# A change to a kernel

A Trainium2 kernel in raw Bass. Each change is traced through the code before it is run; then its result is given, and at the end why.

## The inputs

From the reference program:

~~~python
D_MODEL = 1024
BATCH = 1
SEQ = 512
DEPTH = 2
D_MIX = 1024
DA_HEADS = 4
DA_HEAD_DIM = 64
DA_V_DIM = 2 * DA_HEAD_DIM
DA_QK = DA_HEADS * 2 * DA_HEAD_DIM
DA_WIDTH = DA_HEADS * DA_V_DIM
HG_HEADS = 4
HG_K_DIM = 128
HG_V_DIM = 128
HG_K = HG_HEADS * HG_K_DIM
HG_WIDTH = HG_HEADS * HG_V_DIM
IN_SIZES = (DA_QK, DA_QK, DA_WIDTH, HG_K, HG_K, HG_K, HG_WIDTH, HG_WIDTH)
D_IN = DA_QK * 2 + DA_WIDTH + HG_K * 3 + HG_WIDTH * 2
D_FF = 2816
CONV_WIDTH = 3
ROPE_THETA = 10000.0
Q_BLOCK = 128
CHUNK = 64
EPS = 1e-6
EXP_CLAMP = 30.0
kernel_name = "hybrid_diffattn_hgrn2_convglu_encoder"
_drawn_inputs = setup_inputs
def setup_inputs(seed: int = 0) -> dict:
    key = jax.random.key(seed)
    ks = jax.random.split(key, 24)
    f32 = jnp.float32
    nrm = lambda k, shape, scale: jax.random.normal(k, shape, f32) * scale
    gain = lambda k, shape: 1.0 + 0.02 * jax.random.normal(k, shape, f32)
    x = jax.random.normal(ks[0], (BATCH, SEQ, D_MODEL), f32)
    offsets = jax.random.randint(ks[1], (BATCH, 1), 0, 1024, dtype=jnp.int32)
    positions = (jnp.arange(SEQ, dtype=jnp.int32)[None, :] + offsets).astype(jnp.int32)
    return {
        "x": x,
        "positions": positions,
        "mix_norm_g": gain(ks[2], (DEPTH, D_MODEL)),
        "w_in": nrm(ks[3], (DEPTH, D_MODEL, D_IN), D_MODEL ** -0.5),
        "q_norm_g": gain(ks[4], (DEPTH, DA_HEAD_DIM)),
        "k_norm_g": gain(ks[5], (DEPTH, DA_HEAD_DIM)),
        "lam_q1": nrm(ks[6], (DEPTH, DA_HEAD_DIM), 0.1),
        "lam_k1": nrm(ks[7], (DEPTH, DA_HEAD_DIM), 0.1),
        "lam_q2": nrm(ks[8], (DEPTH, DA_HEAD_DIM), 0.1),
        "lam_k2": nrm(ks[9], (DEPTH, DA_HEAD_DIM), 0.1),
        "diff_out_g": gain(ks[10], (DEPTH, DA_V_DIM)),
        "hg_lb_logits": nrm(ks[11], (DEPTH, 2, HG_K), 0.5),
        "hg_out_g": gain(ks[12], (DEPTH, HG_V_DIM)),
        "w_out": nrm(ks[13], (DEPTH, D_MIX, D_MODEL), D_MIX ** -0.5),
        "ffn_norm_g": gain(ks[14], (DEPTH, D_MODEL)),
        "w_up": nrm(ks[15], (DEPTH, D_MODEL, 2 * D_FF), D_MODEL ** -0.5),
        "conv_w": nrm(ks[16], (DEPTH, CONV_WIDTH, 2 * D_FF), CONV_WIDTH ** -0.5),
        "conv_b": nrm(ks[17], (DEPTH, 2 * D_FF), 0.02),
        "w_down": nrm(ks[18], (DEPTH, D_FF, D_MODEL), D_FF ** -0.5),
    }
def setup_inputs(seed=0):
    import zlib
    import numpy as np
    out = dict(_drawn_inputs(seed))
    spreads = {}
    factors = {'q_norm_g': 4.876,
     'k_norm_g': 4.176,
     'lam_q2': 5.402,
     'diff_out_g': 3.582,
     'hg_out_g': 5.563,
     'ffn_norm_g': 2.987,
     'conv_b': 3.035}
    for name, (base, spread) in spreads.items():
        noise = np.random.default_rng([zlib.crc32(name.encode()), seed]).standard_normal(out[name].shape)
        drawn = base * np.exp(spread * noise) if base else spread * noise
        out[name] = __import__('jax').numpy.asarray(drawn.astype(out[name].dtype))
    for name, factor in factors.items():
        out[name] = (out[name] * factor).astype(out[name].dtype)
    return out
~~~

## The kernel

This version passes the check below. Parts that the changes do not touch are left out, as marked.

~~~python
from contextlib import ExitStack
import numpy as np
import concourse.bass as bass
from concourse import mybir
F32 = mybir.dt.float32
F32R = mybir.dt.float32r
I32 = mybir.dt.int32
U8 = mybir.dt.uint8
ALU = mybir.AluOpType
ACT = mybir.ActivationFunctionType
AX = mybir.AxisListType
P = 128
D = 1024
S = 512
DEPTH = 2
HEADS = 4
HD = 64
DFF = 2816
EPS = 1e-6
KT = D // P
TT = S // P
FT = DFF // P
UNIT = KT * P
N_IN, N_OUT, N_UP, N_DOWN = 32, 8, 2 * FT, FT
U_OUT = N_IN
U_UP = U_OUT + N_OUT
U_DOWN = U_UP + N_UP
UNITS = U_DOWN + N_DOWN
U_ZF, U_ZB, U_HQ, U_HI, U_DQ, U_DK, U_DV, U_HG = range(0, 32, 4)
LEVELS = 11
ITEMS = 2 * (LEVELS + 1)
STEPS = 16
HEAD_ORDER = [("hg", 0), ("hg", 1), ("da", 0), ("da", 1), ("hg", 2), ("hg", 3), ("da", 2), ("da", 3)]
AHEAD = 8
# ... lines 35 to 58 left out
ORDER = schedule()
C_IDENT = 0
C_MEAN_D = C_IDENT + P
C_MEAN_H = C_MEAN_D + P
C_ROT = C_MEAN_H + P
C_FREQ = C_ROT + P
C_LAM = C_FREQ + 1
C_OML = C_LAM + DEPTH
C_EPS = C_OML + DEPTH
C_LN8 = C_EPS + 1
NC = C_LN8 + 1
R_MIXG, R_FFNG, R_QG, R_KG, R_DAG, R_HGG = 0, 8, 16, 17, 18, 19
R_LAM = 20
R_CONV = 24
NR = R_CONV + 8 * (FT + 2)
class Chain:
    def __init__(self, eng, sem, base=0):
        self.eng, self.sem, self.base, self.n = eng, sem, base, 0
    def __call__(self, ins):
        ins.then_inc(self.sem, 1)
        self.n += 1
        self.eng.wait_ge(self.sem, self.base + self.n)
def build(nc, xT, wts, cst, msk, par, lbl, pos, outT):
    ctx = ExitStack()
    mix = ExitStack()
    ffn = ExitStack()
    def sb(name, shape, dt=F32, scope=ctx):
        return scope.enter_context(nc.sbuf_tensor(name, shape, dt))
    def sem(name):
        s = ctx.enter_context(nc.semaphore(name))
        layer_sems.append(s)
        return s
    layer_sems = []
    with ctx:
        x = sb("x", [P, KT, S])
        hH = sb("hH", [P, KT, S], F32R)
        hL = sb("hL", [P, KT, S], F32R)
        raw = sb("raw", [P, 2, UNIT])
        wH = sb("wH", [P, 2, UNIT], F32R)
        wL = sb("wL", [P, 2, UNIT], F32R)
        C = sb("C", [P, NC])
        M = sb("M", [P, 7 * P], U8)
        R = sb("R", [P, NR])
        rms = sb("rms", [P, S])
        sq = sb("sq", [P, 2, S])
# ... lines 104 to 113 left out
        bank = [ctx.enter_context(nc.psum_tensor(f"bank{i}", [P, S], F32)) for i in range(8)]
        KK = sb("KK", [P, 2, HEADS * S], F32, mix)
        QQ = sb("QQ", [P, 2, HEADS * S], F32, mix)
        T = sb("T", [P, 2, HEADS * S], F32, mix)
        A = sb("A", [P, 2, TT, S], F32, mix)
        HI = sb("HI", [P, TT, S], F32, mix)
        V = sb("V", [P, TT, S], F32, mix)
        QK = sb("QK", [P, 8, S], F32, mix)
        E = sb("E", [P, 2, S], F32, mix)
# ... lines 123 to 125 left out
        W = sb("W", [P, S], F32, mix)
# ... lines 127 to 141 left out
        par_in = sem("par_in")
        pos_in = sem("pos_in")
        raw_in = [sem("raw_in0"), sem("raw_in1")]
        w_high = sem("w_high")
        w_split = sem("w_split")
        w_used = sem("w_used")
# ... lines 148 to 151 left out
        x_upd = sem("x_upd")
        sq_ready = sem("sq_ready")
        sq_used = sem("sq_used")
        rms_ln = sem("rms_ln")
        rms_ready = sem("rms_ready")
        hH_ready = sem("hH_ready")
        hL_ready = sem("hL_ready")
# ... lines 159 to 205 left out
        wd_done = sem("wd_done")
        dve_own = sem("dve_own")
        dve_ffn = sem("dve_ffn")
        pre_in = ctx.enter_context(nc.semaphore("pre_in"))
        pre_dve = ctx.enter_context(nc.semaphore("pre_dve"))
        pre_act = ctx.enter_context(nc.semaphore("pre_act"))
        x_in = [ctx.enter_context(nc.semaphore(f"x_in{k}")) for k in range(KT)]
        out_done = ctx.enter_context(nc.semaphore("out_done"))
        def cst_at(c, n=P):
            return C[:, c:c + n]
        def blocks(v, h):
            return v.rearrange("p (n two h) -> p n two h", two=2, h=h)
        def head(t, plane, hd, i=0, n=TT):
            return t[:, plane, hd * S + i * P:hd * S + (i + n) * P]
        def diag(r):
            return bass.AP(tensor=A[:].tensor, offset=r * TT * S, ap=[[2 * TT * S, P], [S + P, TT], [1, P]])
        def gs(hd):
            return T[:, hd // 2, (hd % 2) * 2 * S + S:(hd % 2) * 2 * S + 2 * S]
        def totals(pair, h):
            if h == 1:
                return T[:, :, pair * 2 * S:(pair + 1) * 2 * S]
            if h == 2:
                return wT[:].rearrange("p a k q -> p a (k q)")
            at = pair * 2 * S + S - 4 * S // h
            return T[:, :, at:at + 2 * S // h]
        def token_head(u):
            if U_HI < u <= U_DQ:
                return u - 1 - U_HI
            if U_DV < u <= U_HG:
                return u - 1 - U_DV + 4
            return None
        def score_bank(a, c):
            return bank[(2 if a > AHEAD and a % 2 else 4) + c]
        def scores_after(n):
            return [a for a in ((n + 1,) if n < AHEAD else (n + 1, n + 2) if n == AHEAD else (n + 2,)) if a < STEPS]
        def crossing(t, hd, i, h, left, n=1):
            side = HEADS * S * (1 if left == 0 else -1)
            return bass.AP(tensor=t[:].tensor, offset=left * HEADS * S + hd * S + i * P,
                           ap=[[2 * HEADS * S, P], [2 * h, n * P // (2 * h)], [side + h, 2], [1, h]])
        def out_head(p):
            kind, hd = HEAD_ORDER[p]
            return head(QQ, 0, hd) if kind == "hg" else QK[:, hd, :]
        lraw, le, lp = sm[:, 0:2, :], sm[:, 2:4, :], sm[:, 4:6, :]
        lmax, lsum = sm[:, 6, :], sm[:, 7, :]
        msk32 = KK[:, 0, 0:7 * P].bitcast(I32)
        with nc.Block() as block:
            @block.sync
            def _(sp_):
                for k in range(KT):
                    sp_.dma_start(x[:, k, :], xT[:, k, :]).then_inc(x_in[k], 16)
                sp_.dma_start(msk32, msk).then_inc(pre_in, 16)
                sp_.wait_ge(pre_in, 48)
            @block.vector
            def _(dve):
                ch = Chain(dve, pre_dve)
                dve.wait_ge(pre_in, 48)
                ch(dve.tensor_copy(lmax, lraw[:, 0, :]))
                for l in range(1, DEPTH):
                    ch(dve.tensor_tensor(lmax, lmax, lraw[:, l, :], ALU.max))
                for l in range(DEPTH):
                    ch(dve.tensor_tensor(le[:, l, :], lraw[:, l, :], lmax, ALU.subtract))
                dve.wait_ge(pre_act, 1)
                ch(dve.tensor_copy(lsum, le[:, 0, :]))
                for l in range(1, DEPTH):
                    ch(dve.tensor_tensor(lsum, lsum, le[:, l, :], ALU.add))
                ch(dve.reciprocal(lsum, lsum))
                for l in range(DEPTH):
                    ch(dve.tensor_tensor(lp[:, l, :], le[:, l, :], lsum, ALU.mult))
                ch(dve.tensor_copy(lmax, lp[:, 0, :]))
                for l in range(DEPTH):
                    if l:
                        ch(dve.tensor_tensor(lmax, lmax, lp[:, l, :], ALU.add))
                    ch(dve.tensor_tensor(lball[:, l, :], lmax, lp[:, 0, :], ALU.subtract))
                    ch(dve.tensor_scalar(lball[:, l, :], lball[:, l, :], 0.0, 1.0 - 1e-4, ALU.max, ALU.min))
                ch(dve.tensor_copy(M[:], msk32))
            @block.scalar
            def _(act):
                act.dma_start(lraw, lbl).then_inc(pre_in, 16)
                act.dma_start(C[:], cst).then_inc(pre_in, 16)
                act.wait_ge(pre_dve, 2 * DEPTH)
                act.activation(le, le, ACT.Exp).then_inc(pre_act, 1)
        with nc.Fori(0, DEPTH) as layer:
            with nc.Block() as block:
                @block.sync
                def _(sp_):
                    sp_.dma_start(R[:], par[bass.ds(layer, 1)].rearrange("a p n -> (a p) n")).then_inc(par_in, 16)
                    def load(s, row):
                        sp_.dma_start(raw[:, s, :], wts[bass.ds(row, 1)].rearrange("a p n -> (a p) n"))\
                           .then_inc(raw_in[s], 16)
                    for s in range(2):
                        load(s, layer * UNITS + s)
                    sp_.dma_start(posi, pos).then_inc(pos_in, 16)
                    with sp_.Fori(1, UNITS // 2) as j:
                        for s in range(2):
                            row = layer * UNITS + j * 2 + s
                            sp_.wait_ge(w_split, j * 2 + s - 1)
                            load(s, row)
                @block.gpsimd
                def _(pool):
                    def split(u, s):
                        pool.wait_ge(w_high, u + 1)
                        pool.tensor_tensor(wL[:, s, :], raw[:, s, :], wH[:, s, :].bitcast(F32), ALU.subtract)\
                            .then_inc(w_split, 1)
                    def split_now(u):
                        if u < UNITS:
                            split(u, u % 2)
                    def grow(pair, lv):
                        h = 2 ** (lv - 1)
                        tot = totals(pair, h)
                        pool.wait_ge(lv_mm, 22 * pair + 2 * lv + 2)
                        pool.wait_ge(hg_q, 10 * pair + lv + 1)
                        if pair + lv > 1:
                            pool.wait_ge(hg_k, 8 * pair + lv - 1)
                        if lv == 2:
                            pool.wait_ge(tot_ready, 7 * pair + 1)
                        if 1 < h < 128:
                            for d in range(2):
                                w = tot[:, d, :].rearrange("p (n two) -> p n two", two=2)
                                nxt = pool.tensor_tensor(totals(pair, 2 * h)[:, d, :], w[:, :, 0], w[:, :, 1], ALU.mult)
                            nxt.then_inc(tot_ready, 1)
                        n = S // h
                        for half in range(2):
                            v = blocks(KK[:, half, pair * 2 * S:(pair + 1) * 2 * S], h)[:, :, half, :]
                            w = tot[:, half, :].rearrange("p (n two o) -> p n two o", two=2, o=1)[:, :, 1 - half, :]
                            last = pool.tensor_tensor(v, v, w.to_broadcast([P, n, h]), ALU.mult)
                        last.then_inc(hg_k, 1)
                    def square(p):
                        kind, hd = HEAD_ORDER[p]
                        pool.wait_ge(*((oh_ready, hd + 1) if kind == "hg" else (od_ready, hd + 1)))
                        if p >= 2:
                            pool.wait_ge(o_sum, p - 1)
                        pool.tensor_tensor(sq[:, p % 2, :], out_head(p), out_head(p), ALU.mult).then_inc(o_sq, 1)
                    def post(p):
                        t = tmp[:, p % 2, :]
                        pool.wait_ge(y_ready, p + 1)
                        pool.tensor_scalar(hH[:, p, :], t, 1.0, 1.0, ALU.mult, ALU.mult).then_inc(yH_ready, 1)
                        pool.wait_ge(yH_ready, p + 1)
                        pool.tensor_tensor(hL[:, p, :], t, hH[:, p, :].bitcast(F32), ALU.subtract).then_inc(yL_ready, 1)
                    for kind, n in ORDER:
                        if kind == "unit":
                            if n == 0:
                                split_now(0)
                                split_now(1)
                            split_now(n + 2)
                        elif kind == "item":
                            pair, lv = divmod(n, LEVELS + 1)
                            if 1 <= lv <= 8:
                                grow(pair, lv)
                            if n == ITEMS - 1:
                                square(0)
                                square(1)
                        elif kind == "post":
                            post(n)
                            if n + 2 < 8:
                                square(n + 2)
                    with pool.Fori(N_IN // 2 + 1, UNITS // 2) as j:
                        for s in range(2):
                            split(j * 2 + s, s)
                @block.tensor
                def _(pe):
                    def triple(out, s, a, rhs_h, rhs_l, first, last):
                        pe.matmul(out, wH[:, s, a:a + P], rhs_h, start=first, stop=False)
                        pe.matmul(out, wL[:, s, a:a + P], rhs_h, start=False, stop=False)
                        return pe.matmul(out, wH[:, s, a:a + P], rhs_l, start=False, stop=last)
                    def column(u, out, norm=None):
                        pe.wait_ge(w_split, u + 1)
                        for k in range(KT):
                            if norm is not None:
                                if norm and k == 0:
                                    pe.wait_ge(x_upd, 3)
                                pe.wait_ge(sq_ready, 8 * norm + k + 1)
                                pe.matmul(bank[2][:], cst_at(C_MEAN_D), sq[:, k % 2, :], start=k == 0,
                                          stop=k == KT - 1).then_inc(sq_used, 1)
                                pe.wait_ge(hL_ready, 8 * norm + k + 1)
                            m = triple(out, u % 2, k * P, hH[:, k, :], hL[:, k, :], k == 0, k == KT - 1)
                        m.then_inc(w_used, 1)
                    def unit(u):
                        if u >= 2:
                            pe.wait_ge(unit_ev, u - 1)
                        column(u, bank[u % 2][:], 0 if u == 0 else None)
                        if U_DQ < u <= U_DV:
                            aux(u - 1 - U_DQ)
                        if token_head(u) is not None:
                            to_tokens(token_head(u))
                    def aux(n):
                        pe.wait_ge(qk_sq, n + 1)
                        if n:
                            pe.wait_ge(qk_ln, n)
                            pe.wait_ge(rope_cr, n)
                        else:
                            pe.wait_ge(set_up, 2)
                            pe.wait_ge(tok_ev, 4)
                        pe.matmul(bank[6][:], cst_at(C_MEAN_H), sq[:, n % 2, :], start=True, stop=True)
                        pe.matmul(bank[7][:], rotg[:, n // 4, :], QK[:, n, :], start=True, stop=True).then_inc(qk_aux, 1)
# ... lines 400 to 473 left out
                    def turn(a):
                        if a == 0:
                            pe.wait_ge(tok_ev, 7)
                        else:
                            pe.wait_ge(wT_ready, a)
                        pe.wait_ge(w_ready, a + 1)
                        for k in range(TT):
                            m = pe.transpose(bank[6][:, k * P:k * P + P], W[:, k * P:k * P + P], cst_at(C_IDENT))
                        m.then_inc(tr_mm, 1)
# ... lines 483 to 493 left out
                    def post(p):
                        pe.wait_ge(o_sq, p + 1)
                        if p:
                            pe.wait_ge(o_ln, p)
                        else:
                            pe.wait_ge(unit_ev, N_IN)
                        pe.matmul(bank[1][:], cst_at(C_MEAN_D), sq[:, p % 2, :], start=True, stop=True).then_inc(o_sum, 1)
# ... lines 501 to 540 left out
                    def pair(i, q, first):
                        for c in range(2):
                            b = bank[2 * q + c]
                            if first:
                                if q == 0 and c == 1:
                                    pe.wait_ge(x_upd, 2)
                                if q == 1:
                                    pe.wait_ge(x_upd, 8)
                                    pe.wait_ge(rms_ln, 2)
                                column(U_UP + 2 * q + c, b[:], 1 if q == 0 and c == 0 else None)
                                continue
                            pe.wait_ge(w_split, i * 4 + (U_UP + 2 * q + c + 1))
                            pe.wait_ge(up_ev, i * 4 + (2 * (q - 2) + c + 1))
                            for k in range(KT):
                                m = triple(b[:], c, k * P, hH[:, k, :], hL[:, k, :], k == 0, k == KT - 1)
                            m.then_inc(w_used, 1)
# ... lines 557 to 561 left out
                    def down(k, s, gh, gl, first, last):
                        pe.wait_ge(w_split, k + (U_DOWN + 1))
                        pe.wait_ge(gL_ready, k + 1)
                        for n in range(KT):
                            m_ = n if last else (n + 4) % KT
                            if first and m_ == 0:
                                pe.wait_ge(up_ev, 2 * FT)
                            m = triple(bank[m_][:], s, m_ * P, gh, gl, first, last)
                            if last and m_ < KT - 1:
                                m.then_inc(wd_done, 1)
                        m.then_inc(w_used, 1)
                    for k in range(2):
                        down(k, k, gH[:, k * S:(k + 1) * S], gL[:, k * S:(k + 1) * S], k == 0, False)
# ... lines 575 to 581 left out
                def _(act):
                    eps = cst_at(C_EPS, 1)
                    def high(u, s, turn, first=False, looped=False):
                        act.wait_ge(raw_in[s], turn)
                        if not first:
                            act.wait_ge(w_used, u - 1)
                        if looped:
                            act.sem_inc(gate_w, 1)
                        act.activation(wH[:, s, :], raw[:, s, :], ACT.Copy).then_inc(w_high, 1)
                    def high_now(u):
                        high(u, u % 2, 16 * (u // 2 + 1), u < 2)
                    def prepare(n, col):
                        for k in range(KT):
                            if n:
                                act.wait_ge(x_upd, k + 1)
                                if k == KT - 1:
                                    act.wait_ge(w_used, U_UP)
                            else:
                                act.wait_ge(x_in[k], 16)
                                if k == 0:
                                    act.wait_ge(par_in, 16)
                            act.activation(hH[:, k, :], x[:, k, :], ACT.Identity,
                                           scale=R[:, col + k:col + k + 1]).then_inc(hH_ready, 1)
                            if k >= 2:
                                act.wait_ge(sq_used, 8 * n + k - 1)
                            act.activation(sq[:, k % 2, :], x[:, k, :], ACT.Square).then_inc(sq_ready, 1)
                            if n == 0 and k in (0, 4):
                                high_now(k // 4)
                            if n == 1 and k == 4:
                                high_now(U_UP + 1)
                        act.wait_ge(sq_used, 8 * n + 8)
                        act.activation(rms[:], bank[2][:], ACT.Ln, bias=eps).then_inc(rms_ln, 1)
                        act.wait_ge(rms_ln, n + 1)
                        act.activation(rms[:], rms[:], ACT.Exp, scale=-0.5).then_inc(rms_ready, 1)
                    def logs():
                        nc.scalar.preload_act_table_set("natural_log_exp_and_others")
                    logs()
                    prepare(0, R_MIXG)
                    act.wait_ge(lam_sum, 1)
                    act.activation(lamc[:, 2:4], bank[3][:, 0:2], ACT.Exp, scale=0.5 * D).then_inc(lam_exp, 1)
                    def rope_stats(n):
                        act.wait_ge(qk_aux, n + 1)
                        if n >= 2:
                            act.wait_ge(rope_done, n - 1)
                        r = rstd[:, n % 2, :]
                        act.activation(r, bank[6][:], ACT.Ln, bias=eps).then_inc(qk_ln, 1)
                        act.wait_ge(qk_ln, n + 1)
                        act.activation(r, r, ACT.Exp, scale=-0.5,
                                       bias=cst_at(C_LN8, 1) if n < 4 else 0.0).then_inc(qk_rstd, 1)
                    def tokens(n):
                        act.wait_ge(tok_tr, n + 1)
                        dst = HI if n < 4 else V
                        act.activation(dst[:, :, (n % 4) * P:(n % 4 + 1) * P],
                                       bank[6 + n % 2][:].rearrange("p (i c) -> p i c", i=TT), ACT.Copy)\
                            .then_inc(tok_ev, 1)
                    def unit(u):
# ... lines 638 to 642 left out
                        if u < U_HQ:
# ... lines 644 to 646 left out
                            act.activation(sp[:, u % 2, :], ev[:, u % 2, :], ACT.Sigmoid)
                            act.activation(sn[:, u % 2, :], ev[:, u % 2, :], ACT.Sigmoid, scale=-1.0).then_inc(z_sig, 1)
                        elif u == U_HI + 1:
                            act.wait_ge(angles, 1)
# ... lines 651 to 698 left out
                    def back(a):
                        act.wait_ge(tr_mm, a + 1)
                        if a == 0:
                            act.wait_ge(hg_q, 10 + 4)
                            act.wait_ge(hg_k, 8 + 2)
                            act.wait_ge(tot_ready, 7 + 2)
                        if a >= 2:
                            act.wait_ge(pv_mm, a - 1)
                        act.activation(wT[:, a % 2, :, :], bank[6][:].rearrange("p (k q) -> p k q", k=TT), ACT.Copy)\
                            .then_inc(wT_ready, 1)
                    def exponentials(a):
                        act.wait_ge(neg_max, a + 1)
                        if a == 0:
                            act.wait_ge(rope_cr, 8)
                        else:
                            act.wait_ge(w_ready, a)
                        for c in range(2):
                            e = act.activation(E[:, c, :], score_bank(a, c)[:], ACT.Exp,
                                               bias=sm[:, a, c:c + 1], accum_out=sm[:, a, 2 + c:3 + c])
                        e.then_inc(exps, 1)
                    def head_out(hd):
                        act.wait_ge(pv_mm, 4 * hd + 4)
                        act.activation(QK[:, hd, :], bank[7][:], ACT.Copy).then_inc(od_ready, 1)
                    def post(p):
                        act.wait_ge(o_sum, p + 1)
                        if p >= 2:
                            act.wait_ge(y_ready, p - 1)
                        r = rstd[:, p % 2, :]
                        act.activation(r, bank[1][:], ACT.Ln, bias=eps, scale=float(D // P)).then_inc(o_ln, 1)
                        act.wait_ge(o_ln, p + 1)
                        act.activation(r, r, ACT.Exp, scale=-0.5).then_inc(o_rstd, 1)
                    for kind, n in ORDER:
                        if kind == "unit":
# ... lines 732 to 748 left out
                            post(n)
                    for u in range(U_OUT, U_UP - 1):
                        high_now(u + 2)
                    prepare(1, R_FFNG)
                    def pair(i, q, first):
                        for c, dst in enumerate((ua, uv)):
                            u = U_UP + 2 * q + c + 2
                            if first:
                                high_now(u)
                            else:
                                high(i * 4 + u, c, i * 32 + 16 * (u // 2 + 1), looped=True)
                            if not first:
                                act.wait_ge(g_ready, i * 2 + (q - 1))
                            act.wait_ge(up_ev, i * 4 + (2 * q + c + 1))
                            act.activation(dst[:, q, :], uu[:, q, c, :], ACT.Identity, bias=cw[:, q, 4 * c + 3:4 * c + 4],
                                           scale=cw[:, q, 4 * c + 1:4 * c + 2]).then_inc(conv_init, 1)
                        act.wait_ge(conv_done, i * 4 + (2 * q + 1))
                        act.activation(ua[:, q, :], ua[:, q, :], ACT.Silu).then_inc(silu_done, 1)
                        act.wait_ge(g_ready, i * 2 + (q + 1))
                        act.sem_inc(gate_a, 1)
                        cols = gH[:, q * S:q * S + S] if first else gH[:, bass.ds(i * (2 * S) + q * S, S)]
                        act.activation(cols, gt[:, q, :], ACT.Copy).then_inc(gH_ready, 1)
                    for q in range(2):
                        pair(0, q, True)
# ... lines 773 to 775 left out
                    with act.Fori(U_DOWN // 2 + 1, UNITS // 2) as j:
                        for s in range(2):
                            high(j * 2 + s, s, j * 16 + 16, looped=True)
                @block.vector
                def _(dve):
                    ch = Chain(dve, dve_own)
                    def low(n, k, col):
                        dve.wait_ge(hH_ready, 8 * n + k + 1)
                        dve.scalar_tensor_tensor(hL[:, k, :], x[:, k, :], R[:, col + k:col + k + 1],
                                                 hH[:, k, :].bitcast(F32), ALU.mult, ALU.subtract).then_inc(hL_ready, 1)
                    dve.wait_ge(par_in, 16)
                    lv4 = R[:, R_LAM:R_LAM + 4].rearrange("p (a b) -> p a b", b=2)
                    dve.tensor_tensor(lamc[:, 0:2], lv4[:, :, 0], lv4[:, :, 1], ALU.mult).then_inc(set_up, 1)
                    for k in range(KT):
                        low(0, k, R_MIXG)
                    ch(dve.tensor_copy(lb[:], lball[:].rearrange("p l c -> p (l c)")[:, bass.ds(layer * 8, 8)]))
                    ch(dve.tensor_scalar(omlb[:], lb[:], -1.0, 1.0, ALU.mult, ALU.add))
                    ch(dve.tensor_copy(lamc[:, 4:5], C[:, bass.ds(layer + C_LAM, 1)]))
# ... lines 794 to 798 left out
                    def rotary(part):
                        TWO_PI = 2 * np.pi
# ... lines 801 to 803 left out
                        BIG = float(1.5 * 2 ** 23)
                        PI = float(np.nextafter(np.float32(np.pi), np.float32(0)))
# ... lines 806 to 860 left out
                    def forget(n):
# ... lines 862 to 869 left out
                        ch(dve.tensor_scalar(f, f, 1.0, None, ALU.min))
                        dve.tensor_scalar(head(KK, d, hd), s_n, omlb[:, n:n + 1], None, ALU.mult).then_inc(z_done, 1)
                    def prep(pair):
                        cols = slice(pair * 2 * S, (pair + 1) * 2 * S)
                        if pair:
                            dve.wait_ge(lv_mm, 2 * 7 + 2)
                        dve.wait_ge(z_done, 8)
                        ch(dve.tensor_tensor(kx[:].rearrange("p a t -> p (a t)"), KK[:, 0, cols], KK[:, 1, cols], ALU.add))
                        dve.wait_ge(unit_ev, U_HQ + 2 * pair + 2)
                        dve.tensor_tensor(QQ[:, 0, cols], QQ[:, 1, cols], T[:, 1, cols], ALU.mult).then_inc(hg_q, 1)
                    def item(n):
# ... lines 881 to 883 left out
                            dve.wait_ge(hg_q, 10 * pair + 1)
                            dve.wait_ge(lv_mm, 22 * pair + 2)
                            dve.tensor_tensor(QQ[:, 1, cols], QQ[:, 1, cols], T[:, 0, cols], ALU.mult).then_inc(hg_q, 1)
                        if 1 <= lv <= 7:
                            m = M[:, (lv - 1) * P:lv * P].rearrange("p (o t) -> p o t", o=1).to_broadcast([P, TT, P])
                            for r in range(2):
                                dve.wait_ge(lv_mm, 22 * pair + 2 * lv + r + 1)
# ... lines 891 to 914 left out
                    def row_max(a):
                        dve.wait_ge(sc_mm, a + 1)
                        for c in range(2):
                            m = dve.tensor_reduce(sm[:, a, c:c + 1], score_bank(a, c)[:], axis=AX.X, op=ALU.max, negate=True)
                        m.then_inc(neg_max, 1)
                    def combine(a):
                        dve.wait_ge(exps, a + 1)
                        ch(dve.reciprocal(sm[:, a, 4:6], sm[:, a, 2:4]))
                        ch(dve.tensor_tensor(sm[:, a, 6:7], sm[:, a, 5:6], lamc[:, 7:8], ALU.mult))
                        ch(dve.tensor_scalar(E[:, 0, :], E[:, 0, :], sm[:, a, 4:5], None, ALU.mult))
                        if a:
                            dve.wait_ge(tr_mm, a)
                        dve.scalar_tensor_tensor(W[:], E[:, 1, :], sm[:, a, 6:7], E[:, 0, :], ALU.mult, ALU.add)\
                           .then_inc(w_ready, 1)
                    def post(p):
                        kind, hd = HEAD_ORDER[p]
                        dve.wait_ge(o_rstd, p + 1)
                        if p >= 2:
                            dve.wait_ge(yL_ready, p - 1)
                        t = tmp[:, p % 2, :]
                        if kind == "hg":
                            ch(dve.scalar_tensor_tensor(t, out_head(p), R[:, R_HGG:R_HGG + 1], rstd[:, p % 2, :],
                                                        ALU.mult, ALU.mult))
                            dve.wait_ge(gs_done, hd + 1)
                            dve.tensor_tensor(t, t, gs(hd), ALU.mult).then_inc(y_ready, 1)
                        else:
                            dve.scalar_tensor_tensor(t, out_head(p), dag[:, 0:1], rstd[:, p % 2, :],
                                                     ALU.mult, ALU.mult).then_inc(y_ready, 1)
# ... lines 943 to 967 left out
                    for m_ in range(KT):
                        if m_ < KT - 1:
                            dve.wait_ge(wo_done, m_ + 1)
                        else:
                            dve.wait_ge(w_used, U_UP)
                        dve.tensor_tensor(x[:, m_, :], x[:, m_, :], bank[m_][:], ALU.add).then_inc(x_upd, 1)
                        if m_ >= 1:
                            low(1, m_ - 1, R_FFNG)
                    low(1, KT - 1, R_FFNG)
                    for q in range(2):
                        ch(dve.tensor_copy(cw[:, q, :], R[:, R_CONV + 8 * q:R_CONV + 8 * q + 8]))
                    dve.wait_ge(rms_ready, 2)
                    def pair(i, q, first, own):
                        for c in range(2):
                            dve.wait_ge(w_used, i * 4 + (U_UP + 2 * q + c + 1))
                            dve.tensor_tensor(uu[:, q, c, :], bank[2 * q + c][:], rms[:], ALU.mult).then_inc(up_ev, 1)
                        for c, dst in enumerate((ua, uv)):
                            w = lambda n: cw[:, q, 4 * c + n:4 * c + n + 1]
                            dve.wait_ge(conv_init, i * 4 + (2 * q + c + 1))
                            own(dve.scalar_tensor_tensor(dst[:, q, 1:S], uu[:, q, c, 0:S - 1], w(0), dst[:, q, 1:S],
                                                         ALU.mult, ALU.add))
                            dve.scalar_tensor_tensor(dst[:, q, 0:S - 1], uu[:, q, c, 1:S], w(2), dst[:, q, 0:S - 1],
                                                     ALU.mult, ALU.add).then_inc(conv_done, 1)
                        dve.wait_ge(silu_done, i * 2 + (q + 1))
                        dve.wait_ge(conv_done, i * 4 + (2 * q + 2))
                        dve.tensor_tensor(gt[:, q, :], ua[:, q, :], uv[:, q, :], ALU.mult).then_inc(g_ready, 1)
                        dve.wait_ge(gH_ready, i * 2 + (q + 1))
                        at = slice(q * S, q * S + S) if first else bass.ds(i * (2 * S) + q * S, S)
                        dve.tensor_tensor(gL[:, at], gt[:, q, :], gH[:, at].bitcast(F32), ALU.subtract)\
                           .then_inc(gL_ready, 1)
                        dve.wait_ge(gL_ready, i * 2 + (q + 1))
                        at = R_CONV + 8 * (q + 2)
                        nxt = R[:, at:at + 8] if first else R[:, bass.ds(i * 16 + at, 8)]
                        own(dve.tensor_copy(cw[:, q, :], nxt))
# ... lines 1002 to 1009 left out
                    for m_ in range(KT):
                        if m_ < KT - 1:
                            dve.wait_ge(wd_done, m_ + 1)
                        else:
                            dve.wait_ge(w_used, UNITS)
                        dve.tensor_tensor(x[:, m_, :], x[:, m_, :], bank[m_][:], ALU.add).then_inc(x_upd, 1)
            with nc.Block() as block:
                @block.sync
                def _(sp_):
                    for s in layer_sems:
                        sp_.sem_clear(s)
        with nc.Block() as block:
            @block.sync
            def _(sp_):
                sp_.dma_start(outT, x[:]).then_inc(out_done, 16)
                sp_.wait_ge(out_done, 16)
def constants():
    c = np.zeros((P, NC), np.float32)
# ... lines 1028 to 1046 left out
def masks():
    i = np.arange(P)
    return np.concatenate([((i[:, None] // h) ^ 1) == i[None, :] // h for h in 2 ** np.arange(7)], axis=1)\
        .astype(np.int32)
def columns(w):
    d, r, n = w.shape
    return w.reshape(d, KT, P, n // P, P).transpose(0, 3, 2, 1, 4).reshape(d, n // P, P, KT * P)
def kernel(**inputs):
# ... lines 1055 to 1061 left out
    w_down = g["w_down"].reshape(DEPTH, FT, P, UNIT)
    wts = np.concatenate([columns(part[n]) for n in (4, 5, 3, 6, 0, 1, 2, 7)] + [w_out, w_up, w_down],
                         axis=1).reshape(DEPTH * UNITS, P, UNIT)
    par = np.zeros((DEPTH, P, NR), np.float32)
    par[:, :, R_MIXG:R_MIXG + 8] = g["mix_norm_g"].reshape(DEPTH, KT, P).transpose(0, 2, 1)
    par[:, :, R_FFNG:R_FFNG + 8] = g["ffn_norm_g"].reshape(DEPTH, KT, P).transpose(0, 2, 1)
    for col, name in ((R_QG, "q_norm_g"), (R_KG, "k_norm_g"), (R_LAM, "lam_q1"), (R_LAM + 1, "lam_k1"),
                      (R_LAM + 2, "lam_q2"), (R_LAM + 3, "lam_k2")):
        par[:, :, col] = np.concatenate([g[name], g[name]], axis=1)
    par[:, :, R_DAG] = g["diff_out_g"]
    par[:, :, R_HGG] = g["hg_out_g"]
    conv = np.concatenate([g["conv_w"], g["conv_b"][:, None]], axis=1)
    conv = conv.reshape(DEPTH, 4, 2, FT, P).transpose(0, 4, 3, 2, 1)
    par[:, :, R_CONV:R_CONV + 8 * FT] = conv.reshape(DEPTH, P, 8 * FT)
    lbl = np.ascontiguousarray(g["hg_lb_logits"].reshape(DEPTH, 8, P).transpose(2, 0, 1))
    pos = np.ascontiguousarray(np.broadcast_to(g["positions"].reshape(1, S), (P, S)))
    xT = np.ascontiguousarray(g["x"].reshape(S, KT, P).transpose(2, 1, 0))
    arrays = {"xT": xT, "wts": wts, "cst": constants(), "msk": masks(), "par": par, "lbl": lbl, "pos": pos}
    nc = bacc.Bacc("TRN2", target_bir_lowering=False, num_devices=1)
    aps = {k: nc.dram_tensor(k, a.shape, mybir.dt.from_np(a.dtype), kind="ExternalInput").ap() for k, a in arrays.items()}
    out = nc.dram_tensor("outT", (P, KT, S), F32, kind="ExternalOutput").ap()
# ... lines 1083 to 1087 left out
~~~

## The check

Each version is built for the chip and then run in the instruction-level simulator with its race detector on. The run must end, and the outputs must be finite and agree with the reference within bounds. A version can fail by a data race, a semaphore race, a deadlock, NaN or inf, wrong values, a read of memory that it has not written, or a refusal by the build. The simulator fills memory that was never written with NaN and refuses most reads of bytes that still belong to an earlier tile.

## Change 1, to the kernel above

~~~diff
--- before.py
+++ after.py
@@ -206,7 +206,9 @@
         wd_done = sem("wd_done")
         dve_own = sem("dve_own")
         dve_ffn = sem("dve_ffn")
-        pre_in = ctx.enter_context(nc.semaphore("pre_in"))
+        cst_in = ctx.enter_context(nc.semaphore("cst_in"))
+        bounds_in = ctx.enter_context(nc.semaphore("bounds_in"))
+        masks_in = ctx.enter_context(nc.semaphore("masks_in"))
         pre_dve = ctx.enter_context(nc.semaphore("pre_dve"))
         pre_act = ctx.enter_context(nc.semaphore("pre_act"))
         x_in = [ctx.enter_context(nc.semaphore(f"x_in{k}")) for k in range(KT)]
@@ -245,20 +247,32 @@
         def out_head(p):
             kind, hd = HEAD_ORDER[p]
             return head(QQ, 0, hd) if kind == "hg" else QK[:, hd, :]
+        def next_high(act, k, n):
+            act.activation(hH[:, k, :], x[:, k, :], ACT.Identity, scale=R[:, R_MIXG + k:R_MIXG + k + 1])\
+               .then_inc(hH_ready, 1)
+        def low(dve, k, n, col):
+            dve.wait_ge(hH_ready, 8 * n + k + 1)
+            dve.scalar_tensor_tensor(hL[:, k, :], x[:, k, :], R[:, col + k:col + k + 1], hH[:, k, :].bitcast(F32),
+                                     ALU.mult, ALU.subtract).then_inc(hL_ready, 1)
+        def load_params(sp_, row):
+            sp_.dma_start(R[:], par[row].rearrange("a p n -> (a p) n")).then_inc(par_in, 16)
         lraw, le, lp = sm[:, 0:2, :], sm[:, 2:4, :], sm[:, 4:6, :]
         lmax, lsum = sm[:, 6, :], sm[:, 7, :]
-        msk32 = KK[:, 0, 0:7 * P].bitcast(I32)
         with nc.Block() as block:
             @block.sync
             def _(sp_):
+                load_params(sp_, slice(0, 1))
                 for k in range(KT):
                     sp_.dma_start(x[:, k, :], xT[:, k, :]).then_inc(x_in[k], 16)
-                sp_.dma_start(msk32, msk).then_inc(pre_in, 16)
-                sp_.wait_ge(pre_in, 48)
+                sp_.wait_ge(cst_in, 16)
+            @block.gpsimd
+            def _(pool):
+                pool.wait_ge(w_high, 1)
+                pool.tensor_tensor(wL[:, 0, :], raw[:, 0, :], wH[:, 0, :].bitcast(F32), ALU.subtract).then_inc(w_split, 1)
             @block.vector
             def _(dve):
                 ch = Chain(dve, pre_dve)
-                dve.wait_ge(pre_in, 48)
+                dve.wait_ge(bounds_in, 16)
                 ch(dve.tensor_copy(lmax, lraw[:, 0, :]))
                 for l in range(1, DEPTH):
                     ch(dve.tensor_tensor(lmax, lmax, lraw[:, l, :], ALU.max))
@@ -277,29 +291,41 @@
                         ch(dve.tensor_tensor(lmax, lmax, lp[:, l, :], ALU.add))
                     ch(dve.tensor_tensor(lball[:, l, :], lmax, lp[:, 0, :], ALU.subtract))
                     ch(dve.tensor_scalar(lball[:, l, :], lball[:, l, :], 0.0, 1.0 - 1e-4, ALU.max, ALU.min))
-                ch(dve.tensor_copy(M[:], msk32))
+                for k in range(KT):
+                    low(dve, k, 0, R_MIXG)
             @block.scalar
             def _(act):
-                act.dma_start(lraw, lbl).then_inc(pre_in, 16)
-                act.dma_start(C[:], cst).then_inc(pre_in, 16)
+                act.dma_start(lraw, lbl).then_inc(bounds_in, 16)
+                for s in range(2):
+                    act.dma_start(raw[:, s, :], wts[s]).then_inc(raw_in[s], 16)
+                act.dma_start(C[:], cst).then_inc(cst_in, 16)
+                act.dma_start(M[:].bitcast(I32), msk).then_inc(masks_in, 16)
                 act.wait_ge(pre_dve, 2 * DEPTH)
                 act.activation(le, le, ACT.Exp).then_inc(pre_act, 1)
+                act.wait_ge(raw_in[0], 16)
+                act.activation(wH[:, 0, :], raw[:, 0, :], ACT.Copy).then_inc(w_high, 1)
+                act.wait_ge(par_in, 16)
+                for k in range(KT):
+                    act.wait_ge(x_in[k], 16)
+                    next_high(act, k, 0)
         with nc.Fori(0, DEPTH) as layer:
             with nc.Block() as block:
                 @block.sync
                 def _(sp_):
-                    sp_.dma_start(R[:], par[bass.ds(layer, 1)].rearrange("a p n -> (a p) n")).then_inc(par_in, 16)
                     def load(s, row):
                         sp_.dma_start(raw[:, s, :], wts[bass.ds(row, 1)].rearrange("a p n -> (a p) n"))\
                            .then_inc(raw_in[s], 16)
-                    for s in range(2):
-                        load(s, layer * UNITS + s)
                     sp_.dma_start(posi, pos).then_inc(pos_in, 16)
-                    with sp_.Fori(1, UNITS // 2) as j:
+                    with sp_.Fori(1, UNITS // 2 + 1) as j:
                         for s in range(2):
                             row = layer * UNITS + j * 2 + s
                             sp_.wait_ge(w_split, j * 2 + s - 1)
                             load(s, row)
+                    sp_.wait_ge(dve_ffn, 3 * FT)
+                    load_params(sp_, bass.ds(layer + 1, 1))
+                    for s in range(2):
+                        sp_.wait_ge(raw_in[s], 16 * (UNITS // 2 + 1))
+                    sp_.wait_ge(par_in, 32)
                 @block.gpsimd
                 def _(pool):
                     def split(u, s):
@@ -344,7 +370,6 @@
                     for kind, n in ORDER:
                         if kind == "unit":
                             if n == 0:
-                                split_now(0)
                                 split_now(1)
                             split_now(n + 2)
                         elif kind == "item":
@@ -361,6 +386,7 @@
                     with pool.Fori(N_IN // 2 + 1, UNITS // 2) as j:
                         for s in range(2):
                             split(j * 2 + s, s)
+                    split(UNITS, 0)
                 @block.tensor
                 def _(pe):
                     def triple(out, s, a, rhs_h, rhs_l, first, last):
@@ -590,25 +616,11 @@
                         act.activation(wH[:, s, :], raw[:, s, :], ACT.Copy).then_inc(w_high, 1)
                     def high_now(u):
                         high(u, u % 2, 16 * (u // 2 + 1), u < 2)
-                    def prepare(n, col):
-                        for k in range(KT):
-                            if n:
-                                act.wait_ge(x_upd, k + 1)
-                                if k == KT - 1:
-                                    act.wait_ge(w_used, U_UP)
-                            else:
-                                act.wait_ge(x_in[k], 16)
-                                if k == 0:
-                                    act.wait_ge(par_in, 16)
-                            act.activation(hH[:, k, :], x[:, k, :], ACT.Identity,
-                                           scale=R[:, col + k:col + k + 1]).then_inc(hH_ready, 1)
-                            if k >= 2:
-                                act.wait_ge(sq_used, 8 * n + k - 1)
-                            act.activation(sq[:, k % 2, :], x[:, k, :], ACT.Square).then_inc(sq_ready, 1)
-                            if n == 0 and k in (0, 4):
-                                high_now(k // 4)
-                            if n == 1 and k == 4:
-                                high_now(U_UP + 1)
+                    def square(n, k):
+                        if k >= 2:
+                            act.wait_ge(sq_used, 8 * n + k - 1)
+                        act.activation(sq[:, k % 2, :], x[:, k, :], ACT.Square).then_inc(sq_ready, 1)
+                    def root(n):
                         act.wait_ge(sq_used, 8 * n + 8)
                         act.activation(rms[:], bank[2][:], ACT.Ln, bias=eps).then_inc(rms_ln, 1)
                         act.wait_ge(rms_ln, n + 1)
@@ -616,7 +628,11 @@
                     def logs():
                         nc.scalar.preload_act_table_set("natural_log_exp_and_others")
                     logs()
-                    prepare(0, R_MIXG)
+                    for k in range(KT):
+                        square(0, k)
+                        if k == 1:
+                            high_now(1)
+                    root(0)
                     act.wait_ge(lam_sum, 1)
                     act.activation(lamc[:, 2:4], bank[3][:, 0:2], ACT.Exp, scale=0.5 * D).then_inc(lam_exp, 1)
                     def rope_stats(n):
@@ -749,7 +765,16 @@
                             post(n)
                     for u in range(U_OUT, U_UP - 1):
                         high_now(u + 2)
-                    prepare(1, R_FFNG)
+                    for k in range(KT):
+                        act.wait_ge(x_upd, k + 1)
+                        if k == KT - 1:
+                            act.wait_ge(w_used, U_UP)
+                        act.activation(hH[:, k, :], x[:, k, :], ACT.Identity,
+                                       scale=R[:, R_FFNG + k:R_FFNG + k + 1]).then_inc(hH_ready, 1)
+                        square(1, k)
+                        if k == 4:
+                            high_now(U_UP + 1)
+                    root(1)
                     def pair(i, q, first):
                         for c, dst in enumerate((ua, uv)):
                             u = U_UP + 2 * q + c + 2
@@ -776,18 +801,16 @@
                     with act.Fori(U_DOWN // 2 + 1, UNITS // 2) as j:
                         for s in range(2):
                             high(j * 2 + s, s, j * 16 + 16, looped=True)
+                    high_now(UNITS)
+                    act.wait_ge(par_in, 32)
+                    for k in range(KT):
+                        act.wait_ge(x_upd, KT + k + 1)
+                        next_high(act, k, 2)
                 @block.vector
                 def _(dve):
                     ch = Chain(dve, dve_own)
-                    def low(n, k, col):
-                        dve.wait_ge(hH_ready, 8 * n + k + 1)
-                        dve.scalar_tensor_tensor(hL[:, k, :], x[:, k, :], R[:, col + k:col + k + 1],
-                                                 hH[:, k, :].bitcast(F32), ALU.mult, ALU.subtract).then_inc(hL_ready, 1)
-                    dve.wait_ge(par_in, 16)
                     lv4 = R[:, R_LAM:R_LAM + 4].rearrange("p (a b) -> p a b", b=2)
                     dve.tensor_tensor(lamc[:, 0:2], lv4[:, :, 0], lv4[:, :, 1], ALU.mult).then_inc(set_up, 1)
-                    for k in range(KT):
-                        low(0, k, R_MIXG)
                     ch(dve.tensor_copy(lb[:], lball[:].rearrange("p l c -> p (l c)")[:, bass.ds(layer * 8, 8)]))
                     ch(dve.tensor_scalar(omlb[:], lb[:], -1.0, 1.0, ALU.mult, ALU.add))
                     ch(dve.tensor_copy(lamc[:, 4:5], C[:, bass.ds(layer + C_LAM, 1)]))
@@ -884,6 +907,8 @@
                             dve.wait_ge(hg_q, 10 * pair + 1)
                             dve.wait_ge(lv_mm, 22 * pair + 2)
                             dve.tensor_tensor(QQ[:, 1, cols], QQ[:, 1, cols], T[:, 0, cols], ALU.mult).then_inc(hg_q, 1)
+                        if n == 1:
+                            dve.wait_ge(masks_in, 16)
                         if 1 <= lv <= 7:
                             m = M[:, (lv - 1) * P:lv * P].rearrange("p (o t) -> p o t", o=1).to_broadcast([P, TT, P])
                             for r in range(2):
@@ -972,8 +997,8 @@
                             dve.wait_ge(w_used, U_UP)
                         dve.tensor_tensor(x[:, m_, :], x[:, m_, :], bank[m_][:], ALU.add).then_inc(x_upd, 1)
                         if m_ >= 1:
-                            low(1, m_ - 1, R_FFNG)
-                    low(1, KT - 1, R_FFNG)
+                            low(dve, m_ - 1, 1, R_FFNG)
+                    low(dve, KT - 1, 1, R_FFNG)
                     for q in range(2):
                         ch(dve.tensor_copy(cw[:, q, :], R[:, R_CONV + 8 * q:R_CONV + 8 * q + 8]))
                     dve.wait_ge(rms_ready, 2)
@@ -1013,11 +1038,17 @@
                         else:
                             dve.wait_ge(w_used, UNITS)
                         dve.tensor_tensor(x[:, m_, :], x[:, m_, :], bank[m_][:], ALU.add).then_inc(x_upd, 1)
+                        if m_ >= 1:
+                            low(dve, m_ - 1, 2, R_MIXG)
+                    low(dve, KT - 1, 2, R_MIXG)
             with nc.Block() as block:
                 @block.sync
                 def _(sp_):
                     for s in layer_sems:
                         sp_.sem_clear(s)
+                    for s, n in ((par_in, 16), (raw_in[0], 16), (raw_in[1], 16), (w_high, 1), (w_split, 1),
+                                 (hH_ready, KT), (hL_ready, KT)):
+                        sp_.sem_inc(s, n)
         with nc.Block() as block:
             @block.sync
             def _(sp_):
@@ -1047,7 +1078,7 @@
 def masks():
     i = np.arange(P)
     return np.concatenate([((i[:, None] // h) ^ 1) == i[None, :] // h for h in 2 ** np.arange(7)], axis=1)\
-        .astype(np.int32)
+        .astype(np.uint8).view(np.int32)
 def columns(w):
     d, r, n = w.shape
     return w.reshape(d, KT, P, n // P, P).transpose(0, 3, 2, 1, 4).reshape(d, n // P, P, KT * P)
@@ -1062,17 +1093,18 @@
     w_down = g["w_down"].reshape(DEPTH, FT, P, UNIT)
     wts = np.concatenate([columns(part[n]) for n in (4, 5, 3, 6, 0, 1, 2, 7)] + [w_out, w_up, w_down],
                          axis=1).reshape(DEPTH * UNITS, P, UNIT)
-    par = np.zeros((DEPTH, P, NR), np.float32)
-    par[:, :, R_MIXG:R_MIXG + 8] = g["mix_norm_g"].reshape(DEPTH, KT, P).transpose(0, 2, 1)
-    par[:, :, R_FFNG:R_FFNG + 8] = g["ffn_norm_g"].reshape(DEPTH, KT, P).transpose(0, 2, 1)
+    wts = np.concatenate([wts, np.zeros((2, P, UNIT), np.float32)])
+    par = np.zeros((DEPTH + 1, P, NR), np.float32)
+    par[:DEPTH, :, R_MIXG:R_MIXG + 8] = g["mix_norm_g"].reshape(DEPTH, KT, P).transpose(0, 2, 1)
+    par[:DEPTH, :, R_FFNG:R_FFNG + 8] = g["ffn_norm_g"].reshape(DEPTH, KT, P).transpose(0, 2, 1)
     for col, name in ((R_QG, "q_norm_g"), (R_KG, "k_norm_g"), (R_LAM, "lam_q1"), (R_LAM + 1, "lam_k1"),
                       (R_LAM + 2, "lam_q2"), (R_LAM + 3, "lam_k2")):
-        par[:, :, col] = np.concatenate([g[name], g[name]], axis=1)
-    par[:, :, R_DAG] = g["diff_out_g"]
-    par[:, :, R_HGG] = g["hg_out_g"]
+        par[:DEPTH, :, col] = np.concatenate([g[name], g[name]], axis=1)
+    par[:DEPTH, :, R_DAG] = g["diff_out_g"]
+    par[:DEPTH, :, R_HGG] = g["hg_out_g"]
     conv = np.concatenate([g["conv_w"], g["conv_b"][:, None]], axis=1)
     conv = conv.reshape(DEPTH, 4, 2, FT, P).transpose(0, 4, 3, 2, 1)
-    par[:, :, R_CONV:R_CONV + 8 * FT] = conv.reshape(DEPTH, P, 8 * FT)
+    par[:DEPTH, :, R_CONV:R_CONV + 8 * FT] = conv.reshape(DEPTH, P, 8 * FT)
     lbl = np.ascontiguousarray(g["hg_lb_logits"].reshape(DEPTH, 8, P).transpose(2, 0, 1))
     pos = np.ascontiguousarray(np.broadcast_to(g["positions"].reshape(1, S), (P, S)))
     xT = np.ascontiguousarray(g["x"].reshape(S, KT, P).transpose(2, 1, 0))
~~~

### Trace

1. The diff in order.
 - Semaphores: `pre_in` is replaced by `cst_in`, `bounds_in` and `masks_in`, all outside `layer_sems`.
 - Helpers `next_high`, `low` and `load_params` move to the top; alias `msk32` of `KK` goes.
 - Preamble: SP loads `R` row 0 and `x`; ACT loads `lraw`, `raw[0..1]`, `C` and `M`, then makes `wH` slot 0 and `hH`; Pool makes `wL` slot 0; DVE makes `hL`.
 - Layer SP: the first two loads go, the loop runs to `UNITS // 2 + 1`, then come an `R` load for layer+1 and three waits.
 - Pool: `split_now(0)` goes and `split(UNITS, 0)` comes.
 - ACT: `prepare` becomes `square`, `root` and loops; the tail makes unit 106's high part and `next_high`.
 - DVE: the `par_in` wait and first lows go, a `masks_in` wait comes, and tail lows come.
 - Clear block: seven `sem_inc`s.
 - Host: masks packed as bytes, two zero rows in `wts`, one in `par`.

2. Masks. `.astype(np.uint8).view(np.int32)` turns [128, 896] bytes into [128, 224] words. `M` is [P, 896] U8, so `M[:].bitcast(I32)` is also [P, 224], and the DMA does not cast. The array is C-contiguous, so the view is legal. Each preceding allocation printed has a row that is a multiple of 4 bytes. Who reads `M` before it lands? The printed reader is in `item` under `1 <= lv <= 7`, first at n=1, and `if n == 1: dve.wait_ge(masks_in, 16)` stands just before it. Part of `item` is left out. The semaphore is never cleared, so layer 1's wait holds too.

3. Preamble order. DVE starts after `bounds_in` 16. Its chain counts 1 + 1 + 2 = 4 before the Exp, matching `pre_dve` 2*DEPTH = 4. ACT then waits `raw_in[0]` 16, `par_in` 16 and each `x_in[k]` before `next_high`. DVE `low` reads `R` and `x` without its own DMA wait; its `hH_ready` k+1 comes from ACT after both DMAs, which orders it. Pool waits `w_high` 1, which follows the load of `raw[0]`. `C` is awaited by SP before the block ends. For `raw[1]`, `high_now(1)` waits `raw_in[1]` 16. ACT's operand forms are those the old `prepare` used.

4. Weight ring. UNITS = 32 + 8 + 44 + 22 = 106. The SP loop has j = 1..53.
 - j=1: unit 2 waits `w_split` 1, already met by the preamble; unit 3 waits 2, given by `split_now(1)`.
 - j=30: units 60 and 61 wait 59 and 60, so splits 58 and 59 have read their slots.
 - j=53: unit 106 waits 105, and unit 107 waits 106.
 Pool gives 1 + 105 + 1 = 107. `raw_in[s]` ends at 16 + 53*16 = 864, equal to the new SP wait 16*54. The largest row is 106 + 107 = 213, within the 214 rows of the padded `wts`.

5. Could unit 106 overwrite `wH` or `wL` slot 0 while unit 104 uses it? `high_now(106)` waits `raw_in[0]` 864 and `w_used` 105, which means units 0..104 have finished their matmuls. Those matmuls waited for split 104, so Pool's read of `wH` is over too. `split(106)` follows `w_high` 107, hence the same fact. Unit 107's high part is made in the next layer by `high_now(1)`, after the block boundary has ended unit 105. The suspicion closes.

6. Reload of `R`. SP waits `dve_ffn` 3*FT = 66. Each `pair` calls `own` three times: two convolution steps and one copy of `cw`. The pairs number 2 + 10*2 = 22, giving 66 if all use `dve_ffn`. The lines that choose `own` are left out, so this count is not fully printed; if the first two pairs used the other chain, 60 would be reached and SP would stall. The printed lines give no sign of that. At 66 the last copy out of `R` is complete, since the chain counts completions. ACT's read of `R_FFNG` precedes through `hH_ready` to DVE. Row layer+1 reaches 2, and `par` has 3 rows.

7. Tail dependency cycle? SP's `R` load needs splits through 105 and the convolution pairs, none of which needs the new `R`. ACT needs `par_in` 32 and then `x_upd` 9..16. DVE adds bank 0, gives 9, adds bank 1, gives 10, then `low(0)` waits `hH_ready` 17, which needs only `x_upd` 9. For m_=7, DVE waits `w_used` 106, from PE, and `low(6)` waits 23. The last `low` waits 24 after `x_upd` 16. PE waits for none of these lows.

8. Are `hH` and `hL` free in the tail? Their last readers are the up matmuls. ACT passed `w_used` 105, beyond U_DOWN = 84, so those are done; DVE's `hL` writes follow through `hH_ready`. `low` also reads `x` after ACT saw the update's completion, so DVE's same-engine read-after-write has a semaphore path, one of the cures that the Trainium skill's Vector page names, because the drain alone is no fence.

9. Carry across layers. The next layer expects `par_in` 16, `raw_in` 16 each, `w_high` 1, `w_split` 1, `hH_ready` 8 and `hL_ready` 8. The clear block clears everything and then adds exactly these on the same SP stream. Could a late DMA increment land after the clear? SP awaited 864 on both and `par_in` 32, the full counts, which the DMA page of the Trainium skill makes the sign that all data landed. `pos_in` and its consumer are unchanged in role. Layer 0's entry values from the preamble are the same six counts.

10. Norm order. `square(0, k)` waits `sq_used` k-1 from k=2, so slot k%2 has been consumed. PE unit 0 has `w_split` 1 and `hL_ready` 8 on entry, and needs `sq_ready` 1 first; unit 1 needs `high_now(1)`, issued after square 1. `root(0)` waits `sq_used` 8. For n=1 the order matches the old one, with `hH_ready` 9..16 intact. After the last layer the inputs are zero rows, giving finite unused values, and `x` itself is not altered.

11. Removed waits. DVE's `par_in` wait at layer start is covered in layer 0 by ACT's wait before the block ends, and in layer 1 by SP's wait for 32. Layer-body `x_in` waits are covered by ACT having awaited all eight.

12. Weighing: every count traced meets its wait, and each carried buffer has a completed reader before its overwrite. The riskiest new access is the early reload of `R`, closed by `dve_ffn` 66 subject to the unseen choice of `own`. A stall there, or an objection to the re-seeded semaphores, is the residual risk. The forecast is a pass.

Verdict before the run: it passes the check (chance of passing: 83 in 100).

### Result

The version passed the check.

## Why change 1 passed

A near version failed with a semaphore race:

~~~text
SemaphoreRace: DVE (I-69) waits for semaphore $168 pre_in >= 16, which can be met by Activation (I-118) (incremented it to 16) and also by Activation (I-121) (incremented it to 32): on hardware the wait may pass after either.
~~~

From that version to this one:

~~~diff
--- before.py
+++ after.py
@@ -207,5 +207,6 @@
         dve_own = sem("dve_own")
         dve_ffn = sem("dve_ffn")
-        pre_in = ctx.enter_context(nc.semaphore("pre_in"))
+        cst_in = ctx.enter_context(nc.semaphore("cst_in"))
+        bounds_in = ctx.enter_context(nc.semaphore("bounds_in"))
         masks_in = ctx.enter_context(nc.semaphore("masks_in"))
         pre_dve = ctx.enter_context(nc.semaphore("pre_dve"))
@@ -264,5 +265,5 @@
                 for k in range(KT):
                     sp_.dma_start(x[:, k, :], xT[:, k, :]).then_inc(x_in[k], 16)
-                sp_.wait_ge(pre_in, 32)
+                sp_.wait_ge(cst_in, 16)
             @block.gpsimd
             def _(pool):
@@ -272,5 +273,5 @@
             def _(dve):
                 ch = Chain(dve, pre_dve)
-                dve.wait_ge(pre_in, 16)
+                dve.wait_ge(bounds_in, 16)
                 ch(dve.tensor_copy(lmax, lraw[:, 0, :]))
                 for l in range(1, DEPTH):
@@ -295,8 +296,8 @@
             @block.scalar
             def _(act):
-                act.dma_start(lraw, lbl).then_inc(pre_in, 16)
+                act.dma_start(lraw, lbl).then_inc(bounds_in, 16)
                 for s in range(2):
                     act.dma_start(raw[:, s, :], wts[s]).then_inc(raw_in[s], 16)
-                act.dma_start(C[:], cst).then_inc(pre_in, 16)
+                act.dma_start(C[:], cst).then_inc(cst_in, 16)
                 act.dma_start(M[:].bitcast(I32), msk).then_inc(masks_in, 16)
                 act.wait_ge(pre_dve, 2 * DEPTH)
~~~

The change lets each engine start on only the data it needs, and the easiest break is in the preamble. DVE reads `lraw` after a single DMA, while increments of the `C` load, issued later on the same ACT queue, may land on some DMA engines before the last of `lraw`'s on others. The version before the change put three DMAs on `pre_in` and waited for the full 48, so their order did not matter. Here `dve.wait_ge(bounds_in, 16)` counts only `act.dma_start(lraw, lbl).then_inc(bounds_in, 16)`, and `cst_in` serves `C` alone.

The near version kept `pre_in` for both loads with `dve.wait_ge(pre_in, 16)`. Its message names I-118 and I-121 as increments that can both meet the wait; these are the `lraw` and `C` loads, the only two that increment `pre_in` in that version, with the two `raw` loads issued between them.

The rule is in the message, and the Trainium skill's DMA page agrees: completion is not FIFO per issuing engine, and two DMAs in flight on one semaphore can fill a count together. On a chip DVE could have read `lraw` early (not run).

The carried semaphores also hold: SP waits `raw_in` 864 each and `par_in` 32 before the clear, then adds the seven starting values.

The trace in hindsight. The forecast was right. No one step decided it: steps 4 to 9 closed the ring, the tail and the carry, but step 3 took "DVE starts after `bounds_in` 16" without asking why `lraw` has its own semaphore, and step 12 ranked the `R` reload as riskiest.

Step 9 is false in "the same six counts": seven semaphores are seeded, `par_in`, two `raw_in`, `w_high`, `w_split`, `hH_ready` and `hL_ready`.

Step 6 rested on left-out lines for `dve_ffn` 66; the run ended, so in the simulator that wait is met. The pass also settles there the doubt about the re-seeded semaphores.

To carry over. When a change splits a wait for several DMAs into earlier waits for some of them, check that each partial wait has a semaphore that no other DMA increments unless that increment is ordered after the wait or after the increments the wait counts, because issue order on one queue does not fix which completes first.
